# Start-up of the fused block: conditioning of the first two column blocks, the PE warm-up transposes and the lead matmuls

A Trainium2 kernel in Tile, reviewed for correctness before it was run.

## The reference

~~~python
import jax, jax.numpy as jnp
from jax import lax
import numpy as np
D_MODEL = 2048
BATCH = 1
SEQ = 256
DEPTH = 1
CHUNK = 64
CONV_W = 3
D_CONV = D_MODEL
N_HEADS = 16
N_KV_HEADS = 4
HEAD_DIM = 128
GROUP = N_HEADS // N_KV_HEADS
D_ATTN = N_HEADS * HEAD_DIM
D_KV = N_KV_HEADS * HEAD_DIM
IDX_HEADS = 16
IDX_DIM = 64
IDX_W_SCALE = (IDX_HEADS * IDX_DIM) ** -0.5
TOPK_MAX = 256
Q_BLOCK = 128
D_FF = 5632
ALPHA = (2.0 * DEPTH) ** 0.25
BETA = (8.0 * DEPTH) ** -0.25
LN_EPS = 1e-5
N_MOD = 6
_IN_SIZES = (D_CONV, D_CONV, D_CONV,
             D_ATTN, D_KV, D_KV,
             IDX_HEADS * IDX_DIM, IDX_DIM, IDX_HEADS,
             D_MODEL, D_MODEL)
D_IN = sum(_IN_SIZES)
kernel_name = "hybrid_shortconv_dsa_convffn_deepnorm_adaln"
def layer_norm(x, g, b):
    xf = x.astype(jnp.float32)
    mu = jnp.mean(xf, axis=-1, keepdims=True)
    var = jnp.mean(jnp.square(xf - mu), axis=-1, keepdims=True)
    y = (xf - mu) * lax.rsqrt(var + LN_EPS)
    return (y * g.astype(jnp.float32) + b.astype(jnp.float32)).astype(x.dtype)
def causal_dwconv(h, w):
    S = h.shape[1]
    hp = jnp.pad(h, ((0, 0), (CONV_W - 1, 0), (0, 0)))
    out = hp[:, 0:S] * w[0]
    for j in range(1, CONV_W):
        out = out + hp[:, j:j + S] * w[j]
    return out
def dsa_attention(q, k, v, q_idx, k_idx, w_idx):
    B, S = q.shape[0], q.shape[1]
    topk = min(TOPK_MAX, S // 4)
    nblk = S // Q_BLOCK
    key_pos = jnp.arange(S)
    f32 = jnp.float32
    k_idx32 = k_idx.astype(f32)
    def to_blocks(a):
        return jnp.swapaxes(a.reshape((B, nblk, Q_BLOCK) + a.shape[2:]), 0, 1)
    def block_fn(args):
        blk, qb, qib, wb = args
        q_pos = blk * Q_BLOCK + jnp.arange(Q_BLOCK)
        limit = (q_pos // CHUNK + 1) * CHUNK
        admissible = key_pos[None, :] < limit[:, None]
        dots = jnp.einsum('bqhd,bsd->bqhs', qib.astype(f32), k_idx32)
        score = jnp.einsum('bqh,bqhs->bqs', wb.astype(f32), jax.nn.relu(dots))
        score = jnp.where(admissible[None], score, -jnp.inf)
        _, sel = lax.top_k(score, topk)
        valid = sel < limit[None, :, None]
        ks = jax.vmap(lambda kb, ib: kb[ib])(k, sel)
        vs = jax.vmap(lambda vb, ib: vb[ib])(v, sel)
        qg = qb.reshape(B, Q_BLOCK, N_KV_HEADS, GROUP, HEAD_DIM)
        logits = jnp.einsum('bqngd,bqknd->bqngk', qg.astype(f32), ks.astype(f32)) * (HEAD_DIM ** -0.5)
        logits = jnp.where(valid[:, :, None, None, :], logits, -jnp.inf)
        p = jax.nn.softmax(logits, axis=-1)
        o = jnp.einsum('bqngk,bqknd->bqngd', p, vs.astype(f32))
        return o.reshape(B, Q_BLOCK, D_ATTN).astype(q.dtype)
    out = lax.map(block_fn, (jnp.arange(nblk), to_blocks(q), to_blocks(q_idx), to_blocks(w_idx)))
    return jnp.swapaxes(out, 0, 1).reshape(B, S, D_ATTN)
def setup_inputs(seed: int = 0) -> dict:
    key = jax.random.key(seed)
    ks = jax.random.split(key, 20)
    f32 = jnp.float32
    L = DEPTH
    def nrm(k, shape, scale):
        return jax.random.normal(k, shape, f32) * scale
    return {
        "x": nrm(ks[0], (BATCH, SEQ, D_MODEL), 1.0),
        "c": nrm(ks[1], (BATCH, D_MODEL), 1.0),
        "w_cond": nrm(ks[2], (L, D_MODEL, N_MOD * D_MODEL), 0.2 * D_MODEL ** -0.5),
        "b_cond": nrm(ks[3], (L, N_MOD * D_MODEL), 0.01),
        "w_in": nrm(ks[4], (L, D_MODEL, D_IN), D_MODEL ** -0.5),
        "conv_a": nrm(ks[5], (L, CONV_W, D_CONV), CONV_W ** -0.5),
        "idx_kn_g": 1.0 + nrm(ks[6], (L, IDX_DIM), 0.02),
        "idx_kn_b": nrm(ks[7], (L, IDX_DIM), 0.02),
        "w_a": nrm(ks[8], (L, D_CONV, D_MODEL), D_CONV ** -0.5),
        "w_b": nrm(ks[9], (L, D_ATTN, D_MODEL), D_ATTN ** -0.5),
        "w_o": nrm(ks[10], (L, D_MODEL, D_MODEL), BETA * D_MODEL ** -0.5),
        "ln1_g": 1.0 + nrm(ks[11], (L, D_MODEL), 0.02),
        "ln1_b": nrm(ks[12], (L, D_MODEL), 0.02),
        "w_up": nrm(ks[13], (L, D_MODEL, 2 * D_FF), D_MODEL ** -0.5),
        "conv_f": nrm(ks[14], (L, CONV_W, D_FF), CONV_W ** -0.5),
        "w_down": nrm(ks[15], (L, D_FF, D_MODEL), BETA * D_FF ** -0.5),
        "ln2_g": 1.0 + nrm(ks[16], (L, D_MODEL), 0.02),
        "ln2_b": nrm(ks[17], (L, D_MODEL), 0.02),
    }
def reference(x, c, w_cond, b_cond, w_in, conv_a, idx_kn_g, idx_kn_b, w_a, w_b, w_o,
              ln1_g, ln1_b, w_up, conv_f, w_down, ln2_g, ln2_b):
    B, S, D = x.shape
    offsets = [int(o) for o in np.cumsum(_IN_SIZES)[:-1]]
    c_act = jax.nn.silu(c)
    for l in range(DEPTH):
        mod = (jnp.einsum('bd,de->be', c_act, w_cond[l]) + b_cond[l])[:, None, :]
        sh_m, sc_m, g_m, sh_f, sc_f, g_f = jnp.split(mod, N_MOD, axis=-1)
        u = x * (1.0 + sc_m) + sh_m
        proj = jnp.einsum('bsd,de->bse', u, w_in[l])
        cb, cc, ch, q, k, v, qi, ki, wi, ga, gb = jnp.split(proj, offsets, axis=-1)
        y_a = cb * causal_dwconv(cc * ch, conv_a[l])
        ki = layer_norm(ki, idx_kn_g[l], idx_kn_b[l])
        y_b = dsa_attention(q.reshape(B, S, N_HEADS, HEAD_DIM),
                            k.reshape(B, S, N_KV_HEADS, HEAD_DIM),
                            v.reshape(B, S, N_KV_HEADS, HEAD_DIM),
                            qi.reshape(B, S, IDX_HEADS, IDX_DIM),
                            ki,
                            wi * IDX_W_SCALE)
        merged = (jax.nn.sigmoid(ga) * jnp.einsum('bsc,cd->bsd', y_a, w_a[l])
                  + jax.nn.sigmoid(gb) * jnp.einsum('bsc,cd->bsd', y_b, w_b[l]))
        mix_out = jnp.einsum('bsd,de->bse', merged, w_o[l])
        x = layer_norm(ALPHA * x + (1.0 + g_m) * mix_out, ln1_g[l], ln1_b[l])
        u = x * (1.0 + sc_f) + sh_f
        h_act, h_gate = jnp.split(jnp.einsum('bsd,df->bsf', u, w_up[l]), 2, axis=-1)
        h_act = causal_dwconv(h_act, conv_f[l])
        y = jnp.einsum('bsf,fd->bsd', jax.nn.gelu(h_act) * h_gate, w_down[l])
        x = layer_norm(ALPHA * x + (1.0 + g_f) * y, ln2_g[l], ln2_b[l])
    return x
_first_inputs = setup_inputs
def setup_inputs(seed=0):
    import zlib
    import numpy as np
    out = dict(_first_inputs(seed))
    spreads = {}
    factors = {'b_cond': 4.503,
     'idx_kn_g': 8.0,
     'idx_kn_b': 8.0,
     'ln1_g': 2.769,
     'ln1_b': 2.753,
     'ln2_g': 2.91,
     'ln2_b': 2.827}
    for name, (base, spread) in spreads.items():
        noise = np.random.default_rng([zlib.crc32(name.encode()), seed]).standard_normal(out[name].shape)
        drawn = base * np.exp(spread * noise) if base else spread * noise
        out[name] = __import__('jax').numpy.asarray(drawn.astype(out[name].dtype))
    for name, factor in factors.items():
        out[name] = (out[name] * factor).astype(out[name].dtype)
    return out
_narrow_inputs = setup_inputs
def setup_inputs(seed=0):
    out = dict(_narrow_inputs(seed))
    wider = {'idx_kn_g': 7.9, 'idx_kn_b': 9.12, 'ln2_g': 3.26, 'ln2_b': 3.27}
    for name, times in wider.items():
        mean = out[name].mean()
        out[name] = (mean + times * (out[name] - mean)).astype(out[name].dtype)
    return out
_drawn_inputs = setup_inputs
def setup_inputs(seed=0):
    import zlib
    import numpy as np
    out = dict(_drawn_inputs(seed))
    spreads = {}
    factors = {}
    for name, (base, spread) in spreads.items():
        noise = np.random.default_rng([zlib.crc32(name.encode()), seed]).standard_normal(out[name].shape)
        drawn = base * np.exp(spread * noise) if base else spread * noise
        out[name] = __import__('jax').numpy.asarray(drawn.astype(out[name].dtype))
    for name, factor in factors.items():
        out[name] = (out[name] * factor).astype(out[name].dtype)
    return out
~~~

## The kernel before

This version passed the check below.

Parts that the change does not touch are left out, as marked.

~~~python
from contextlib import ExitStack
import numpy as np
import concourse.bass as bass
import concourse.tile as tile
from concourse import mybir
from concourse._compat import with_exitstack
from concourse.masks import make_identity
F32 = mybir.dt.float32
F32R = mybir.dt.float32r
AF = mybir.ActivationFunctionType
ALU = mybir.AluOpType
AX = mybir.AxisListType
P = 128
D = 2048
S = 256
KB = D // P
NT = S // P
G4 = 4
DFF = 5632
NFF = DFF // P
FF1 = 24
HEADS, KVH, HD = 16, 4, 128
IH, IDIM = 16, 64
TOPK = 64
CHUNK = 64
EPS = 1e-5
ALPHA = 2.0 ** 0.25
LOGIT_SCALE = HD ** -0.5
IDX_SCALE = (IH * IDIM) ** -0.5
NEG = -3.0e38
TAKEN = -3.3e38
OFF = -1.0e37
NSEG = 16
SEGS = ((0, 2, 4, 10, 512), (0, 4, 10, 16, 512), (2, 4, 0, 10, 512), (4, 8, 0, 10, 512),
        (4, 8, 10, 16, 512), (8, 12, 10, 16, 512), (8, 16, 0, 8, 256), (8, 12, 8, 10, 512),
        (12, 16, 8, 16, 512))
AHEAD = 3
LOADS = 4
SMALL_BLOCKS = 6
WARM = (6, 8, 10)
SMALL = 10
C_B, C_C, C_H, C_Q, C_K, C_V, C_QI, C_KI, C_GA, C_GB = (
    0, 2048, 4096, 6144, 8192, 8704, 9216, 10240, 10320, 12368)
class Step:
    def __init__(self, src, mm, after, width, cond, hold, by_hand):
        self.src, self.mm, self.after, self.width = src, mm, after, width
        self.cond, self.hold, self.by_hand = cond, hold, by_hand
        self.r = self.w = None
        self.small = False
class Load:
    def __init__(self, src, width, use, small=False):
        self.src, self.width, self.use, self.small = src, width, use, small
@with_exitstack
def hybrid_block(ctx: ExitStack, tc: tile.TileContext, t, out):
    nc = tc.nc
    PSUM = bass.MemoryType.PSUM
    const = ctx.enter_context(tc.tile_pool(name="const", bufs=1))
    wts = ctx.enter_context(tc.tile_pool(name="wts", bufs=1))
    acts = ctx.enter_context(tc.tile_pool(name="acts", bufs=1))
    tmp = ctx.enter_context(tc.tile_pool(name="tmp", bufs=1))
    psum = ctx.enter_context(tc.tile_pool(name="psum", bufs=1, space=PSUM))
    stream = []
    def step(src, mm=None, after=None, width=D, cond=0.0, hold=None, by_hand=False):
        s = Step(src, mm, after, width, cond, hold, by_hand)
        stream.append(s)
        return s
    def do(f, *a):
        stream.append(lambda: f(*a))
    def mark():
        m = object()
        stream.append(m)
        return m
    def row(ap, n0, n):
        return bass.AP(tensor=ap.tensor, offset=ap.offset + n0, ap=[[0, P], [1, n]])
    def act(name, dt=F32):
        return acts.tile([P, G4, S], dt, tag="act", bufs=25, name=name)
    def rows_tile(name):
        return acts.tile([P, NT, 512], F32, tag="act", bufs=25, name=name)
    def t1k(name):
        return tmp.tile([P, S], F32, tag="t1k", bufs=5, name=name)
    def bank(name):
        return psum.tile([P, 512], F32, tag="mm", bufs=5, name=name)
    def abank(name):
        return psum.tile([P, 512], F32, tag="at", bufs=3, name=name)
    def raw(src, width=D):
        r = wts.tile([P, D], F32, tag="raw", bufs=LOADS, name="raw")
        nc.sync.dma_start(r[:, :width], src)
        return r
    def upper(s, r):
        n = s.width
        hi = wts.tile([P, D], F32R, tag="hi", bufs=4, name="hi")
        nc.scalar.copy(hi[:, :n], r[:, :n])
        s.r, s.w = r, (hi,)
    def lower(s):
        n, r, (hi,) = s.width, s.r, s.w
        lo = wts.tile([P, D], F32R, tag="lo", bufs=4, name="lo")
# ... lines 97 to 101 left out
    class Split:
        def __init__(self, name):
            self.name, self.tiles = name, []
        def pair(self, b):
            if b // 2 == len(self.tiles):
                self.tiles.append(acts.tile([P, 2, 2, S], F32R, tag="act", bufs=25, name=f"{self.name}{b}"))
# ... lines 108 to 113 left out
    def wstat(ps, w, x, m=P):
        hi, lo = w
        for k in range(KB):
            wh, wl = hi[:, k * m:(k + 1) * m], lo[:, k * m:(k + 1) * m]
            nc.tensor.matmul(ps, wh, x.both(k), start=k == 0, stop=k == KB - 1, skip_group_check=True)
            nc.tensor.matmul(ps[:, :S], wl, x.parts(k)[0], start=False, stop=k == KB - 1, skip_group_check=True)
    def total(dst, ps):
        nc.scalar.copy(dst, ps[:, S:])
        yield 2
        nc.vector.tensor_add(dst, dst, ps[:, :S])
    def xstat(ps, w, x, b0, n, first=False, last=False):
        s = slice(n * P, (n + 1) * P)
        hi, lo = w
        for i in range(G4):
            xh, xl = x.parts(b0 + i)
            o = slice(i * 512, (i + 1) * 512)
            a, z = first and i == 0, last and i == G4 - 1
            nc.tensor.matmul(ps, xh[:, s], hi[:, o], start=a, stop=False, skip_group_check=True)
            nc.tensor.matmul(ps, xh[:, s], lo[:, o], start=False, stop=False, skip_group_check=True)
            nc.tensor.matmul(ps, xl[:, s], hi[:, o], start=False, stop=z, skip_group_check=True)
    def xstat_halves(pair, w, x, b0, n, first=False, last=False):
        s = slice(n * P, (n + 1) * P)
        hi, lo = w
        for c, ps in enumerate(pair):
            for i in range(G4):
                xh, xl = x.parts(b0 + i)
                o = slice(i * 512 + c * 256, i * 512 + c * 256 + 256)
                nc.tensor.matmul(ps[:, :256], xh[:, s], hi[:, o], start=first and i == 0, stop=False,
                                 skip_group_check=True)
                nc.tensor.matmul(ps[:, :256], xh[:, s], lo[:, o], start=False, stop=False, skip_group_check=True)
                nc.tensor.matmul(ps[:, :256], xl[:, s], hi[:, o], start=False, stop=last and i == G4 - 1,
                                 skip_group_check=True)
            if last:
                yield c
    def row_of(cols, dst, g0=0):
        for g, x in enumerate(dst, g0):
            ps = abank("row")
            for i in range(4):
                k = 4 * g + i
                nc.tensor.transpose(ps[:, i * P:(i + 1) * P], cols[:, k:k + 1].to_broadcast([P, P]), ident)
            nc.scalar.copy(x, ps)
    def flat(x):
# ... lines 156 to 159 left out
    def beside(work, *a):
        do(lambda: spawn(work(*a)))
    def hop(phase):
        for threads in (ends_, sides):
# ... lines 164 to 173 left out
    const_mhalf = const.tile([P, 1], F32)
    c_col = const.tile([P, KB], F32)
    ident = const.tile([P, P], F32)
    c_b = tmp.tile([P, D], F32, tag="row", name="c_b")
    bcond = const.tile([P, 6, KB], F32)
    mod = const.tile([P, 6, KB], F32)
    half_sums = const.tile([P, 2, 2], F32)
    lead_sums = const.tile([P, 8], F32)
    conv_a = const.tile([P, KB, 3], F32)
    conv_f = const.tile([P, NFF, 3], F32)
    ln1 = const.tile([P, 2, KB], F32)
    idx_gb = const.tile([P, 2, 2], F32)
    mhalf = const_mhalf
    def dot(p, k):
        def use(r):
            nc.vector.scalar_tensor_tensor(
                r, r, 1.0, c_b, op0=ALU.mult, op1=ALU.mult, accum_out=mod[:, p, k:k + 1])
            if p > 1 and k == KB - 1:
                nc.vector.tensor_add(mod[:, p], mod[:, p], bcond[:, p])
        return Load(t["w_cond"][p * KB + k], D, use)
    later = [(p, k) for p in (2, 3, 4, 5) for k in range(KB)]
    def conditioned(p):
        stream.append(p)
    def later_dot():
        return dot(*later.pop(0))
    u = Split("u")
    xt = {}
    def xload(g, a=0, b=G4):
        if g not in xt:
            xt[g] = act(f"xt{g}")
        nc.sync.dma_start(xt[g][:, a:b], t["x_t"][g][:, a:b])
    def modulate(k):
        g, i = divmod(k, G4)
# ... lines 207 to 210 left out
        if k > 0:
            nc.scalar.activation(x, x, AF.Identity, scale=scale, bias=shift)
            nc.gpsimd.tensor_sub(lo, x, hi.bitcast(F32))
    def half_dot(p, k, h):
        def use(r):
            nc.vector.scalar_tensor_tensor(
                r, r, 1.0, c_b[:, h * 1024:(h + 1) * 1024], op0=ALU.mult, op1=ALU.mult,
                accum_out=half_sums[:, p, h:h + 1])
        return Load(t["w_cond"][p * KB + k][:, h * 1024:(h + 1) * 1024], 1024, use, True)
    def half_sum(k):
        nc.vector.tensor_add(half_sums[:, :, 0], half_sums[:, :, 0], bcond[:, :2, k])
        nc.vector.tensor_add(mod[:, :2, k], half_sums[:, :, 0], half_sums[:, :, 1])
    def modulated(k):
        g, i = divmod(k, G4)
        small = k < SMALL_BLOCKS
        items = [half_dot(p, k, h) for p in range(2) for h in range(2)] if small else [dot(0, k), dot(1, k)]
        if i == 2 and g < 3:
            items.insert(0, lambda: xload(g + 1))
# ... lines 229 to 231 left out
        def end():
            if small:
                half_sum(k)
            else:
                nc.vector.tensor_add(mod[:, :2, k], mod[:, :2, k], bcond[:, :2, k])
            spawn(make())
        return items + [end]
# ... lines 239 to 244 left out
    def seg_blocks(ps, w, k, i, n, c, first, last):
        hi, lo = w
        xh, xl = u.parts(k)
        a = slice(i * n + c * P, i * n + (c + 1) * P)
        nc.tensor.matmul(ps, hi[:, a], xh, start=first, stop=False, skip_group_check=True)
        nc.tensor.matmul(ps, hi[:, a], xl, start=False, stop=False, skip_group_check=True)
        nc.tensor.matmul(ps, lo[:, a], xh, start=False, stop=last, skip_group_check=True)
    def seg_tokens(ps, w, k0, k1, n, first=True, last=True):
        hi, lo = w
        for m in range(NT):
            s = slice(m * P, (m + 1) * P)
            for k in range(k0, k1):
                xh, xl = u.parts(k)
                a = slice((k - k0) * n, (k - k0 + 1) * n)
                nc.tensor.matmul(ps[m], xh[:, s], hi[:, a], start=first and k == k0, stop=False)
                nc.tensor.matmul(ps[m], xh[:, s], lo[:, a], start=False, stop=False)
                nc.tensor.matmul(ps[m], xl[:, s], hi[:, a], start=False, stop=last and k == k1 - 1)
    def seg_unit(sg, u, half, w, ps, first, last):
        k0, k1, _, _, n = SEGS[sg]
# ... lines 264 to 284 left out
    def blocks(to):
        items = [x for k in range(made[0], to) for x in modulated(k)]
        made[0] = max(to, made[0])
        return items
    def segments(sgs, u0, u1, to=0, late=1, each=None, then=None):
        n = SEGS[sgs[0]][4]
        units = [(u, h) for u in range(u0, u1) for h in ((None,) if n == 512 else (0, 1))]
        items, n0, at = blocks(to), 0, 0
        for i, (u, half) in enumerate(units):
            ps = []
            for sg in sgs:
# ... lines 296 to 298 left out
                        ps += [bank("s") for _ in range(n // 256)]
                    seg_unit(sg, u, half, w, ps, sg == sgs[0], sg == sgs[-1])
                def after(u=u, half=half, ps=ps):
                    seg_end(u, half, ps, SEGS[sgs[0]][0] == 0)
                    if then:
                        then(u)
                    return
                    yield
                j = u - ua if half is None else 2 * (u - ua) + half
                x = step(t[f"w_s{sg}"][j], mm, after if sg == sgs[-1] else None, (k1 - k0) * n)
                x.small = sg == 0
                at += 1
                n1 = len(items) * at // (len(units) * len(sgs) - late)
                stream.extend(items[n0:n1])
                n0 = n1
            if each:
                each(i)
    lead_ps = []
    def lead_mm(k, w):
        hi, lo = w
        for j in range(4):
            if k == 0:
                lead_ps.append([(bank if 2 * j + i < 5 else abank)("lead") for i in range(2)])
            ps = lead_ps[j]
            a = slice(j * 512, (j + 1) * 512)
            if j in by_token:
                seg_tokens(ps, (hi[:, a], lo[:, a]), k, k + 1, 512, k == 0, k == 1)
                continue
            for c in range(4):
                seg_blocks(ps[c // 2][:, c % 2 * S:(c % 2 + 1) * S], w, k, j, 512, c,
                           k == 0 and c % 2 == 0, k == 1)
    def lead_split(r, w, j):
        a = slice(j * 512, (j + 1) * 512)
        nc.scalar.copy(w[0][:, a], r[:, a])
        nc.vector.tensor_sub(w[1][:, a], r[:, a], w[0][:, a].bitcast(F32))
    def first():
        nc.sync.dma_start(c_col, t["c"])
        nc.scalar.activation(c_col, c_col, AF.Silu)
        make_identity(nc, ident)
        nc.vector.memset(mhalf, -0.5)
        nc.vector.memset(idx_gb, 0.0)
        ct = flat(act("cond"))
        cond = {(p, h): flat(act("cond")) for p, h in ((0, 0), (1, 0), (1, 1))}
        pieces = [(0, 0, 0, 1024), (1, 0, 0, 1024), (1, 1, 0, 512), (1, 1, 512, 1024)]
        for i, (p, h, a, b) in enumerate(pieces):
            if i == 1:
                nc.sync.dma_start(ct, t["w_c0"])
            nc.sync.dma_start(cond[p, h][:, a:b], t["w_cond"][p * KB][:, h * 1024 + a:h * 1024 + b])
        r = wts.tile([P, D], F32, tag="raw", bufs=LOADS, name="raw")
        nc.sync.dma_start(r[:, :512], t["w_l"][0][:, :512])
        xload(0, 0, 1)
        nc.sync.dma_start(bcond, t["b_cond"])
        for j in range(1, 4):
            nc.sync.dma_start(r[:, j * 512:(j + 1) * 512], t["w_l"][0][:, j * 512:(j + 1) * 512])
        xload(0, 1, G4)
        warm, cs = bank("warm"), bank("cond")
        def keep_warm(n, x):
            for _ in range(n):
                nc.tensor.transpose(warm[:, :P], x, ident)
        keep_warm(WARM[0], ident)
        for g in range(4):
            ps = (bank if g == 3 else abank)("row")
            for i in range(4):
                nc.tensor.transpose(ps[:, i * P:(i + 1) * P],
                                    c_col[:, 4 * g + i:4 * g + i + 1].to_broadcast([P, P]), ident)
            (nc.vector.tensor_copy if g % 2 else nc.scalar.copy)(c_b[:, g * 512:(g + 1) * 512], ps)
        keep_warm(WARM[1], ident)
        for k in range(8):
            nc.tensor.matmul(cs[:, :1], ct[:, k * P:(k + 1) * P], c_col[:, 8 + k:9 + k], start=k == 0, stop=k == 7)
        keep_warm(WARM[2], cond[1, 1][:, -P:])
        shift = lead_sums[:, 5:6]
        nc.scalar.copy(shift, cs[:, :1])
        for i, (p, h, a, b) in enumerate(pieces):
            x = cond[p, h][:, a:b]
            nc.vector.scalar_tensor_tensor(
                x, x, 1.0, c_b[:, h * 1024 + a:h * 1024 + b], op0=ALU.mult, op1=ALU.mult,
                accum_out=lead_sums[:, i:i + 1])
        nc.gpsimd.tensor_scalar_add(bcond[:, 1:3], bcond[:, 1:3], 1.0)
        nc.gpsimd.tensor_scalar_add(bcond[:, 4:], bcond[:, 4:], 1.0)
        nc.gpsimd.tensor_add(shift, shift, bcond[:, 0, 0:1])
        nc.vector.tensor_add(lead_sums[:, 4:5], lead_sums[:, 2:3], lead_sums[:, 3:4])
        nc.vector.tensor_add(mod[:, :2, 0], lead_sums[:, :2], lead_sums[:, 5:3:-1])
        nc.vector.tensor_add(mod[:, 1:2, 0], mod[:, 1:2, 0], bcond[:, 1, 0:1])
        w = [[wts.tile([P, D], F32R, tag=x, bufs=4, name=x) for x in ("hi", "lo")] for _ in range(2)]
        nc.scalar.copy(w[0][0][:, :512], r[:, :512])
        modulate(0)
        x, (xh, xl) = xt[0][:, 0, :], u.parts(0)
        xm = t1k("xm")
        nc.vector.tensor_scalar(xm, x, mod[:, 1, 0:1], mod[:, 0, 0:1], op0=ALU.mult, op1=ALU.add)
        nc.gpsimd.tensor_sub(w[0][1][:, :512], r[:, :512], w[0][0][:, :512].bitcast(F32))
        nc.vector.tensor_sub(xl, xm, xh.bitcast(F32))
        leads.extend([r, w])
    leads = []
    def second():
        r, w = leads[:2]
        for j in range(1, 4):
            lead_split(r, w[0], j)
        lead_mm(0, w[0])
    def third(q):
        w = leads[1]
        modulate(1)
        for j in range(4):
            lead_split(q, w[1], j)
        lead_mm(1, w[1])
    def lead_ends():
        for j in range(4):
            for h in range(2):
                nc.scalar.copy(flat(dst[j])[:, h * 512:(h + 1) * 512], lead_ps[j][h])
    def constants():
        nc.sync.dma_start(conv_a, t["conv_a"])
        nc.sync.dma_start(conv_f, t["conv_f"])
        nc.sync.dma_start(ln1, t["ln1_cols"])
        for j in range(2):
            nc.sync.dma_start(idx_gb[64 * j:64 * j + 64, j, :], t["idx_gb"])
    do(first)
    do(second)
    stream.extend(half_dot(p, 1, h) for p in range(2) for h in range(2))
    do(half_sum, 1)
    stream.append(Load(t["w_l"][1], D, third))
    stream.extend(["split", "split"])
    stream.extend(blocks(3))
    do(lead_ends)
    segments((0,), 4, 10, 4, 2)
    do(constants)
    segments((1,), 10, 16, 8, 1)
    segments((2, 3), 0, 10, 12)
    def conv3(dst, x, w):
        for j in (1, 2):
            nc.vector.scalar_tensor_tensor(
                dst[:, j:], x[:, :S - j], w[:, 2 - j:3 - j], dst[:, j:], op0=ALU.mult, op1=ALU.add)
    off = []
    def rstd(dst, var):
        nc.vector.tensor_scalar_add(dst, var, EPS)
        nc.gpsimd.tensor_tensor(dst, dst, mhalf, op=ALU.pow)
    def indexer():
        yield 3
        zz = tmp.tile([P, NT, 2, P], F32, tag="rl", bufs=3, name="zz")
        nc.vector.memset(zz, 0.0)
        kiT = tmp.tile([P, 2, S], F32, tag="kiT", name="kiT")
        wi = tmp.tile([P, NT, IH], F32, tag="wi", name="wi")
        ps = abank("kwT")
        for n in range(NT):
            nc.tensor.transpose(ps[:, n * 256:n * 256 + 80], kw[:80, n * P:(n + 1) * P], ident[:80, :80])
        yield 1
        mvs, rss = [], []
        for n in range(NT):
            pn = ps[:, n * 256:n * 256 + 80]
            nc.scalar.activation(wi[:, n, :], pn[:, 64:80], AF.Copy, scale=IDX_SCALE)
            st = tmp.tile([P, 6], F32, tag="st6", bufs=2, name="st")
            mv = tmp.tile([P, 2], F32, tag="mv", bufs=2, name="mv")
            rs = tmp.tile([P, 1], F32, tag="rs", bufs=2, name="rs")
            nc.vector.bn_stats(st, pn[:, :64])
            nc.vector.bn_aggr(mv, st)
            rstd(rs, mv[:, 1:2])
            mvs.append(mv)
            rss.append(rs)
        yield 2
        for n in range(NT):
            for j in range(2):
                nc.vector.tensor_scalar(
                    zz[:, n, j, 64 * j:64 * j + 64], ps[:, n * 256:n * 256 + 64], mvs[n][:, 0:1], rss[n],
# ... lines 460 to 463 left out
        for j in range(2):
            for n in range(NT):
                a = slice(j * S + n * P, j * S + (n + 1) * P)
                nc.tensor.transpose(pz[:, a], zz[:, n, j, :], ident)
        yield 1
        for j in range(2):
# ... lines 470 to 475 left out
        for n in range(NT):
            nk = (n + 1) * P
            per = 512 // nk
            sc = tmp.tile([P, S], F32, tag="sc", bufs=2, name="sc")[:, :nk]
            for h0 in range(0, IH, 2 * per):
                pd = []
                for h1 in (h0, h0 + per):
                    pd.append(abank("dots"))
                    for i in range(per):
                        h = h1 + i
                        nc.tensor.matmul(
                            pd[-1][:, i * nk:(i + 1) * nk], qi[h // 8][:, h // 2 % 4, n * P:(n + 1) * P],
                            kiT[:, h % 2, :nk], start=True, stop=True)
                yield 1
                rls = []
                for ps in pd:
                    rls.append(tmp.tile([P, 512], F32, tag="rl", bufs=3, name="rl"))
# ... lines 493 to 504 left out
        for n in range(NT):
# ... lines 506 to 509 left out
            m8 = tmp.tile([P, 8], F32, tag="m8", bufs=2, name="m8")
# ... lines 511 to 518 left out
    def attend(g, n):
# ... lines 520 to 526 left out
        for h0 in range(0, 4, per):
            pl.append(abank("lg"))
            for i in range(per):
                nc.tensor.matmul(
                    pl[-1][:, i * nk:(i + 1) * nk], q[g][:, h0 + i, n * P:(n + 1) * P],
                    kT[:, g, :nk], start=True, stop=True)
        yield 1
        for ps, h0 in zip(pl, range(0, 4, per)):
# ... lines 535 to 537 left out
        mx = tmp.tile([P, 4], F32, tag="mx", bufs=2, name="mx")
        nc.vector.tensor_reduce(mx, lg, axis=AX.X, op=ALU.max, negate=True)
        yield 2
        sm = tmp.tile([P, 4], F32, tag="sm", bufs=2, name="sm")
# ... lines 542 to 550 left out
        for k in range(n + 1):
            pt.append(abank("pT"))
            for i in range(4):
                nc.tensor.transpose(pt[-1][:, i * P:(i + 1) * P], lg[:, i, k * P:(k + 1) * P], ident)
        yield 1
        pTs = []
        for ps in pt:
            pTs.append(tmp.tile([P, 512], F32, tag="rl", bufs=3, name="pT"))
# ... lines 559 to 561 left out
        for k, pT in enumerate(pTs):
            nc.tensor.matmul(po, vt[:, k, g * P:(g + 1) * P], pT, start=k == 0, stop=k == n)
        yield 1
        nc.scalar.copy(o[g][:, :, n * P:(n + 1) * P], po.rearrange("p (a b) -> p a b", a=4))
    def attention():
        while len(off) < NT:
            yield 1
        for g in range(KVH):
            for n in range(NT):
                spawn(attend(g, n))
                for _ in range(2 + n):
                    yield 1
    segments((4, 5), 10, 16, 16, 3)
    kws = []
    def kw_mm(w):
# ... lines 577 to 580 left out
    def meanwhile(j):
# ... lines 582 to 584 left out
        if j == 3:
            do(lambda: ends_.append([qi_there(), 1]))
    def qi_there():
        scored[0] = 1
        return
        yield
    segments((6,), 0, 8, each=meanwhile)
    cv = []
    def convolve(g):
# ... lines 594 to 596 left out
        for h in range(2):
            yield 3
            pt = bank("pz")
            for i in range(2):
                for n in range(NT):
                    c = (2 * h + i) * P
                    nc.tensor.transpose(pt[:, i * S + n * P:i * S + (n + 1) * P], cc[g][:, n, c:c + P], ident)
            yield 1
            for i in range(2):
# ... lines 606 to 611 left out
    def pair_done(u):
        if u % 2:
            spawn(convolve((u - 8) // 2))
    segments((7, 8), 8, 10, then=pair_done)
    segments((8,), 10, 16, then=pair_done)
    ya = Split("ya")
    for j in range(KB):
# ... lines 619 to 622 left out
        def after(j=j, ps=ps):
# ... lines 624 to 630 left out
            nc.vector.tensor_sub(lo, y, hi.bitcast(F32))
        step(t["w_in"][j], mm, after, cond=0.1)
    def columns(name, w, c, x, each):
        ps = []
        for g in range(4):
            def mm(w, g=g):
                if g == 0:
                    ps.extend([bank(name), bank(name)])
                for n in range(NT):
                    xstat(ps[n], w, x, g * G4, n, g == 0, g == 3)
            def after():
# ... lines 642 to 644 left out
                yield
            step(t[w][c * 4 + g], mm, after if g == 3 else None, cond=0.75)
    def gated(c, x, gate, w, m):
        sg = []
# ... lines 649 to 667 left out
    def merged(c):
# ... lines 669 to 673 left out
        for h in range(2):
            for i in range(2):
                for n in range(NT):
                    b = (2 * h + i) * P
                    nc.tensor.transpose(pts[h][:, i * S + n * P:i * S + (n + 1) * P], m[:, n, b:b + P], ident)
        yield 1
        for h in range(2):
# ... lines 681 to 692 left out
    ab = const.tile([P, 2, KB], F32)
    st = tmp.tile([P, NT, 8, 6], F32, tag="stats", bufs=1, name="st1")
    u2 = Split("u2")
    def gate_rows():
        gm.extend(flat(x)[:, h * 512:(h + 1) * 512] for x in (act("gm"), act("gm")) for h in range(2))
        row_of(mod[:, 2, :], gm)
    def residual(c):
# ... lines 700 to 709 left out
    def moments(st, n):
        mv = tmp.tile([P, 2], F32, tag="mv", bufs=2, name="mv")
        rs = tmp.tile([P, 1], F32, tag="rs", bufs=2, name="rs")
# ... lines 713 to 715 left out
    def offset(mean, rs):
        off = tmp.tile([P, 1], F32, tag="nmr", bufs=2, name="nmr")
# ... lines 718 to 756 left out
    def modulated2(n, g, ps):
        x = tmp.tile([P, G4, P], F32, tag="rl", bufs=3, name="u2")
# ... lines 759 to 780 left out
    def up_hi(j, k, n):
        hi = firsts[j].w[0]
        y = fp[j].rearrange("p (a b) -> p a b", a=2)[:, :, n * P:(n + 1) * P]
        nc.tensor.matmul(y, hi[:, k * P:(k + 1) * P], u2.pair(k)[:, k % 2, :, n * P:(n + 1) * P],
                         start=k == 0 and n == 0, stop=False, skip_group_check=True)
    def up_lo(j, k):
        lo = firsts[j].w[1]
        nc.tensor.matmul(fp[j][:, :S], lo[:, k * P:(k + 1) * P], u2.parts(k)[0], start=False, stop=k == KB - 1,
                         skip_group_check=True)
    saved = {}
    def first_norm():
# ... lines 792 to 800 left out
    def first_norm2():
# ... lines 802 to 804 left out
        xs = [modulated2(0, g, pts[g]) for g in range(1)]
        halves = xstat_halves(po[1:], ends[2].w, mg, 3 * G4, 1, False, True)
        for g in range(4):
            if g == 2:
# ... lines 809 to 812 left out
            for h in range(2):
                hi = upper2(0, g, xs[g], h)
                if 2 * g + h < 7:
                    lower2(0, g, xs[g], h, hi, nc.gpsimd)
        last = hi
        next(halves)
# ... lines 819 to 822 left out
        normed(1, rs, off1, (2, 3))
        fp.extend([bank("ha"), bank("hg")])
        for k in range(KB):
            for j in range(2):
# ... lines 827 to 851 left out
        for j in (1, 2):
            for k in range(KB):
                up_lo(j, k)
    stream.append(Load(firsts[0].src, D, lambda r: (upper(firsts[0], r), lower(firsts[0]))))
    do(first_norm)
    for s_ in firsts[1:]:
        stream.append(Load(s_.src, D, lambda r, s_=s_: upper(s_, r)))
    do(first_norm2)
    normed_mark = mark()
    stream.append("split")
    lnr = {}
    def ln_load(c):
        gr = lnr[c] = rows_tile("lnrow")
        nc.sync.dma_start(gr[:, 0, :], row(t["ln1_g"], c * 512, 512))
        nc.sync.dma_start(gr[:, 1, :], row(t["ln1_b"], c * 512, 512))
    def ln_apply(c):
        gr = lnr[c]
        for n in range(NT):
            nc.gpsimd.tensor_mul(v[c][:, n, :], v[c][:, n, :], gr[:, 0, :])
            nc.gpsimd.tensor_add(v[c][:, n, :], v[c][:, n, :], gr[:, 1, :])
    st2 = tmp.tile([P, NT, 8, 6], F32, tag="stats2", bufs=1, name="st2")
    gf, ln2 = [], []
    def output(n):
# ... lines 875 to 878 left out
        for c in range(4):
            y = v[c][:, n, :]
            nc.vector.scalar_tensor_tensor(y, y, rs, ln2[c][:, 1, :], op0=ALU.mult, op1=ALU.add)
            nc.sync.dma_start(out[n * P:(n + 1) * P, c * 512:(c + 1) * 512], y)
    def channel(h, f, f0, hold):
        pa, pg, y = [], [], []
# ... lines 885 to 911 left out
        if f == 0:
            do(lambda: (pa.append(fp[0]), pg.append(fp[1]), spawn(after_a(), ends_)))
            second_g.append(after_g)
        elif f == 1:
            do(lambda: (pa.append(fp[2]), spawn(after_a(), ends_)))
            step(t["w_up"][NFF + f], mm_g, after_g, cond=0.37, hold=hold)
            do(lambda: spawn(second_g[0](), ends_))
        else:
            step(t["w_up"][f], mm_a, after_a, cond=0.37, hold=hold)
            step(t["w_up"][NFF + f], mm_g, after_g, cond=0.37, hold=hold)
    second_g = []
    def down_rows(c, n, p, half, a0=0, a1=512):
        a = slice(a0, a1)
        x = v[c][:, n, a]
        y = tmp.tile([P, 512], F32, tag="rl", bufs=3, name="yd")[:, :a1 - a0]
# ... lines 927 to 933 left out
    def second_gate():
        row_ = tmp.tile([P, D], F32, tag="row", name="gf")
        gf.extend(row_[:, g * 512:(g + 1) * 512] for g in range(4))
        row_of(mod[:, 5, :], gf)
    def ln2_load(c):
        ln2.append(rows_tile("ln2"))
        nc.sync.dma_start(ln2[c][:, 0, :], row(t["ln2_g"], c * 512, 512))
        nc.sync.dma_start(ln2[c][:, 1, :], row(t["ln2_b"], c * 512, 512))
    for half, (f0, f1) in enumerate(((0, FF1), (FF1, NFF))):
        h = Split(f"h{half}")
        for f in range(f0, f1):
            channel(h, f, f0, normed_mark)
            if half == 0 and f in (4, 7, 10, 13):
                do(ln_load, (f - 4) // 3)
            if half == 0 and f in (6, 9, 12, 15):
                do(ln_apply, (f - 6) // 3)
        if half == 0:
            conditioned(5)
            do(second_gate)
        else:
            for c in range(4):
                do(ln2_load, c)
        ng = (f1 - f0) // G4
        for c in range(4):
# ... lines 958 to 970 left out
            if final:
                last = [step(t["w_down"][c * (NFF // G4) + f0 // G4 + g]) for g in range(ng - 3, ng)]
                def finish(pm=pm, h=h, ng=ng):
# ... lines 974 to 980 left out
                    output(1)
                do(finish)
    steps = [s for s in stream if isinstance(s, Step)]
    order, passed, at, credit = [], set(), 0, 0.0
    split_to = {upper: 0, lower: 0}
    def split_next(part, to):
        while split_to[part] < min(to, len(steps)):
# ... lines 988 to 990 left out
            if not x.by_hand:
                order.append(Load(x.src, x.width, lambda r, x=x: upper(x, r), x.small) if part is upper
                             else lambda x=x: lower(x))
            split_to[part] += 1
    for s in stream:
        if isinstance(s, int):
            while later and later[0][0] <= s:
# ... lines 998 to 1001 left out
        elif not isinstance(s, Step):
            if isinstance(s, Load) or callable(s):
                order.append(s)
            else:
                passed.add(s)
        else:
# ... lines 1008 to 1011 left out
            if later:
                credit += s.cond
                if credit >= 1.0:
                    credit -= 1.0
# ... lines 1016 to 1020 left out
            if s.after:
                order.append(lambda s=s: spawn(s.after(), ends_))
    loads = [x for x in order if isinstance(x, Load)]
    begun, used, held = {}, 0, {False: 0, True: 0}
    def small(src, width):
        r = flat(act("raw"))
        nc.sync.dma_start(r[:, :width], src)
        return r
    with tc.manual_schedule():
        for x in order:
            if not isinstance(x, Load):
                x()
                continue
            for i in range(used, min(used + 12, len(loads))):
                y = loads[i]
                if i not in begun and held[y.small] < (SMALL if y.small else LOADS - 1 + (used > 0)):
                    held[y.small] += 1
                    begun[i] = small(y.src, y.width) if y.small else raw(y.src, y.width)
            held[x.small] -= 1
            used += 1
            x.use(begun.pop(used - 1))
def _columns(w):
    k, n = w.shape
    return np.ascontiguousarray(w.reshape(k // P, P, n // P, P).transpose(2, 1, 0, 3)).reshape(n // P, P, k)
def _rows(w):
    k, n = w.shape
    w = w.reshape(k // 512, 4, P, n // 512, 512).transpose(3, 0, 2, 1, 4)
    return np.ascontiguousarray(w).reshape(n // 512 * (k // 512), P, 2048)
def _segment(w, k0, k1, u0, u1, n):
    w = w[k0 * P:k1 * P, u0 * 512:u1 * 512].reshape(k1 - k0, P, -1, n).transpose(2, 1, 0, 3)
    return np.ascontiguousarray(w).reshape(w.shape[0], P, (k1 - k0) * n)
def _layout(a):
    x, w_in = a["x"][0], a["w_in"][0]
    both = np.stack([w_in[:, C_C:C_H].reshape(D, 4, 512), w_in[:, C_H:C_Q].reshape(D, 4, 512)], 2)
    seg = np.concatenate([w_in[:, a:b] for a, b in (
        (C_QI, C_KI), (C_K, C_V), (C_V, C_QI), (C_Q, C_K))] + [both.reshape(D, 2 * D)], 1)
    return {
        "x": x.reshape(NT, P, D).transpose(1, 0, 2),
        "x_t": x.T.reshape(KB // G4, G4, P, S).transpose(0, 2, 1, 3),
        "c": a["c"].reshape(KB, P).T,
        "w_cond": a["w_cond"][0].T.reshape(6 * KB, P, D),
        "b_cond": a["b_cond"][0].reshape(6, KB, P).transpose(2, 0, 1),
        "w_c0": a["w_cond"][0][D // 2:, :P].reshape(8, P, P).transpose(1, 0, 2).reshape(P, 8 * P),
        "w_l": seg[:2 * P, :D].reshape(2, P, D),
        "w_in": _columns(w_in[:, :C_C]),
        "w_g": _rows(w_in[:, C_GA:]),
        "w_ki": w_in[:, C_KI:C_KI + 80].reshape(KB, P, 80).transpose(1, 0, 2).reshape(P, KB * 80),
        **{f"w_s{i}": _segment(seg, *g) for i, g in enumerate(SEGS)},
        "conv_a": a["conv_a"][0].reshape(3, KB, P).transpose(2, 1, 0),
        "idx_gb": np.stack([a["idx_kn_g"][0], a["idx_kn_b"][0]], 1),
        "w_a": _rows(a["w_a"][0]),
        "w_b": _rows(a["w_b"][0]),
        "w_o": _rows(a["w_o"][0]),
        "ln1_cols": np.stack([a["ln1_g"][0], a["ln1_b"][0]]).reshape(2, KB, P).transpose(2, 0, 1),
        "ln1_g": a["ln1_g"][0],
        "ln1_b": a["ln1_b"][0],
        "w_up": _columns(a["w_up"][0]),
        "conv_f": a["conv_f"][0].reshape(3, NFF, P).transpose(2, 1, 0),
        "w_down": _rows(a["w_down"][0]),
        "ln2_g": a["ln2_g"][0],
        "ln2_b": a["ln2_b"][0],
    }
def build(shapes):
    import concourse.bacc as bacc
    nc = bacc.Bacc("TRN2", target_bir_lowering=False, num_devices=1, dynamic_dma_scratch_size=512)
    t = {n: nc.dram_tensor(f"in_{n}", list(s), F32, kind="ExternalInput").ap() for n, s in shapes.items()}
    out = nc.dram_tensor("out", [S, D], F32, kind="ExternalOutput").ap()
    with tile.TileContext(nc, schedule_with_timeline_sim=True) as tc:
        hybrid_block(tc, t, out)
    return nc
def kernel(**inputs):
    from concourse.bass_utils import run_bass_kernel_spmd
    arrays = {n: np.ascontiguousarray(v) for n, v in _layout({k: np.asarray(v) for k, v in inputs.items()}).items()}
    nc = build({n: v.shape for n, v in arrays.items()})
    r = run_bass_kernel_spmd(nc, [{f"in_{n}": v for n, v in arrays.items()}], core_ids=[0])
    return r.results[0]["out"].reshape(1, S, D)
~~~

## The change

The change shortens the start of the kernel. Half of the second block's shift dot product moves from VectorE to eight small TensorE matmuls, as the first block already did, with both weight slices packed into `w_c01`. The bias load and its `+1.0` adds go to the front, the first low-part subtraction moves from GpSimd to VectorE, and the warm-up transposes are redistributed, with a fresh group just before the second lead matmul, so that the PE clock stays up.

~~~diff
--- before.py
+++ after.py
@@ -36,9 +36,9 @@
         (12, 16, 8, 16, 512))
 AHEAD = 3
 LOADS = 4
 SMALL_BLOCKS = 6
-WARM = (6, 8, 10)
+WARM = (6, 8, 18, 8)
 SMALL = 10
 C_B, C_C, C_H, C_Q, C_K, C_V, C_QI, C_KI, C_GA, C_GB = (
     0, 2048, 4096, 6144, 8192, 8704, 9216, 10240, 10320, 12368)
 class Step:
@@ -331,24 +331,26 @@
         a = slice(j * 512, (j + 1) * 512)
         nc.scalar.copy(w[0][:, a], r[:, a])
         nc.vector.tensor_sub(w[1][:, a], r[:, a], w[0][:, a].bitcast(F32))
     def first():
+        make_identity(nc, ident)
         nc.sync.dma_start(c_col, t["c"])
+        nc.sync.dma_start(bcond, t["b_cond"])
         nc.scalar.activation(c_col, c_col, AF.Silu)
-        make_identity(nc, ident)
+        nc.gpsimd.tensor_scalar_add(bcond[:, 1:3], bcond[:, 1:3], 1.0)
+        nc.gpsimd.tensor_scalar_add(bcond[:, 4:], bcond[:, 4:], 1.0)
         nc.vector.memset(mhalf, -0.5)
         nc.vector.memset(idx_gb, 0.0)
         ct = flat(act("cond"))
         cond = {(p, h): flat(act("cond")) for p, h in ((0, 0), (1, 0), (1, 1))}
         pieces = [(0, 0, 0, 1024), (1, 0, 0, 1024), (1, 1, 0, 512), (1, 1, 512, 1024)]
         for i, (p, h, a, b) in enumerate(pieces):
             if i == 1:
-                nc.sync.dma_start(ct, t["w_c0"])
+                nc.sync.dma_start(ct, t["w_c01"][0])
             nc.sync.dma_start(cond[p, h][:, a:b], t["w_cond"][p * KB][:, h * 1024 + a:h * 1024 + b])
         r = wts.tile([P, D], F32, tag="raw", bufs=LOADS, name="raw")
         nc.sync.dma_start(r[:, :512], t["w_l"][0][:, :512])
         xload(0, 0, 1)
-        nc.sync.dma_start(bcond, t["b_cond"])
         for j in range(1, 4):
             nc.sync.dma_start(r[:, j * 512:(j + 1) * 512], t["w_l"][0][:, j * 512:(j + 1) * 512])
         xload(0, 1, G4)
         warm, cs = bank("warm"), bank("cond")
@@ -364,18 +366,17 @@
             (nc.vector.tensor_copy if g % 2 else nc.scalar.copy)(c_b[:, g * 512:(g + 1) * 512], ps)
         keep_warm(WARM[1], ident)
         for k in range(8):
             nc.tensor.matmul(cs[:, :1], ct[:, k * P:(k + 1) * P], c_col[:, 8 + k:9 + k], start=k == 0, stop=k == 7)
-        keep_warm(WARM[2], cond[1, 1][:, -P:])
+        keep_warm(1, cond[1, 1][:, -P:])
+        keep_warm(WARM[2], ident)
         shift = lead_sums[:, 5:6]
         nc.scalar.copy(shift, cs[:, :1])
         for i, (p, h, a, b) in enumerate(pieces):
             x = cond[p, h][:, a:b]
             nc.vector.scalar_tensor_tensor(
                 x, x, 1.0, c_b[:, h * 1024 + a:h * 1024 + b], op0=ALU.mult, op1=ALU.mult,
                 accum_out=lead_sums[:, i:i + 1])
-        nc.gpsimd.tensor_scalar_add(bcond[:, 1:3], bcond[:, 1:3], 1.0)
-        nc.gpsimd.tensor_scalar_add(bcond[:, 4:], bcond[:, 4:], 1.0)
         nc.gpsimd.tensor_add(shift, shift, bcond[:, 0, 0:1])
         nc.vector.tensor_add(lead_sums[:, 4:5], lead_sums[:, 2:3], lead_sums[:, 3:4])
         nc.vector.tensor_add(mod[:, :2, 0], lead_sums[:, :2], lead_sums[:, 5:3:-1])
         nc.vector.tensor_add(mod[:, 1:2, 0], mod[:, 1:2, 0], bcond[:, 1, 0:1])
@@ -384,19 +385,27 @@
         modulate(0)
         x, (xh, xl) = xt[0][:, 0, :], u.parts(0)
         xm = t1k("xm")
         nc.vector.tensor_scalar(xm, x, mod[:, 1, 0:1], mod[:, 0, 0:1], op0=ALU.mult, op1=ALU.add)
-        nc.gpsimd.tensor_sub(w[0][1][:, :512], r[:, :512], w[0][0][:, :512].bitcast(F32))
         nc.vector.tensor_sub(xl, xm, xh.bitcast(F32))
-        leads.extend([r, w])
+        nc.vector.tensor_sub(w[0][1][:, :512], r[:, :512], w[0][0][:, :512].bitcast(F32))
+        leads.extend([r, w, keep_warm, cs])
     leads = []
     def second():
         r, w = leads[:2]
         for j in range(1, 4):
             lead_split(r, w[0], j)
         lead_mm(0, w[0])
+    def second_col(r):
+        cs = leads[3]
+        for k in range(8):
+            nc.tensor.matmul(cs[:, :1], r[:, k * P:(k + 1) * P], c_col[:, 8 + k:9 + k], start=k == 0, stop=k == 7)
+    def second_sum():
+        nc.vector.tensor_copy(half_sums[:, 0, 1:2], leads[3][:, :1])
+        half_sum(1)
     def third(q):
         w = leads[1]
+        leads[2](WARM[3], ident)
         modulate(1)
         for j in range(4):
             lead_split(q, w[1], j)
         lead_mm(1, w[1])
@@ -411,17 +420,19 @@
         for j in range(2):
             nc.sync.dma_start(idx_gb[64 * j:64 * j + 64, j, :], t["idx_gb"])
     do(first)
     do(second)
-    stream.extend(half_dot(p, 1, h) for p in range(2) for h in range(2))
-    do(half_sum, 1)
+    stream.append(half_dot(0, 1, 0))
+    stream.append(Load(t["w_c01"][1], 1024, second_col, True))
+    stream.extend(half_dot(1, 1, h) for h in range(2))
+    do(second_sum)
     stream.append(Load(t["w_l"][1], D, third))
     stream.extend(["split", "split"])
     stream.extend(blocks(3))
     do(lead_ends)
     segments((0,), 4, 10, 4, 2)
     do(constants)
-    segments((1,), 10, 16, 8, 1)
+    segments((1,), 10, 16, 8, 2)
     segments((2, 3), 0, 10, 12)
     def conv3(dst, x, w):
         for j in (1, 2):
             nc.vector.scalar_tensor_tensor(
@@ -1059,9 +1070,9 @@
         "x_t": x.T.reshape(KB // G4, G4, P, S).transpose(0, 2, 1, 3),
         "c": a["c"].reshape(KB, P).T,
         "w_cond": a["w_cond"][0].T.reshape(6 * KB, P, D),
         "b_cond": a["b_cond"][0].reshape(6, KB, P).transpose(2, 0, 1),
-        "w_c0": a["w_cond"][0][D // 2:, :P].reshape(8, P, P).transpose(1, 0, 2).reshape(P, 8 * P),
+        "w_c01": a["w_cond"][0][D // 2:, :2 * P].reshape(8, P, 2, P).transpose(2, 1, 0, 3).reshape(2, P, 8 * P),
         "w_l": seg[:2 * P, :D].reshape(2, P, D),
         "w_in": _columns(w_in[:, :C_C]),
         "w_g": _rows(w_in[:, C_GA:]),
         "w_ki": w_in[:, C_KI:C_KI + 80].reshape(KB, P, 80).transpose(1, 0, 2).reshape(P, KB * 80),
~~~

## The check

The check is the build for the chip, then a run in the instruction-level simulator with its race detector on. The run must end, and the outputs must be finite and agree with the reference within bounds. The ways it can end:

A. it passes
B. a data race: two accesses to the same memory (SBUF, PSUM or DRAM) that nothing orders, a PSUM bank conflict among them
C. a semaphore race: a wait that different increments can meet, or an increment or clear that is not ordered with a wait and can change what the wait sees
D. deadlock or hang: instructions wait on each other for ever, whether the build finds the cycle, the simulator stops, or the run times out
E. NaN or inf turns up in an output or on the way
F. wrong values: finite, but they differ from the reference by more than the check allows
G. a read of memory that was never written or still holds another tile's data, or an access out of bounds
H. the build refuses the kernel: no space, an operand or instruction that the hardware rules do not allow, or a check of the builder such as low-precision accumulation
I. the chip stops the program with an error

## The review, before the run

**PSUM slots in the lead phase (least trusted).** The helpers are `bank` (tag `mm`, `bufs=5`) and `abank` (tag `at`, `bufs=3`). Each tile is `[P, 512]` fp32, which is one 2 KiB bank, so the two tags take all eight banks that the Trainium skill's page "PSUM — Partial Sum Buffer" gives per partition.

`lead_mm(0, …)` creates eight accumulators with `(bank if 2 * j + i < 5 else abank)("lead")`: five of `mm` and three of `at`. All of them stay live until `lead_ends`, because `lead_mm(1, …)` adds to them.

Before the change, `warm`, `cs` and the `g == 3` row tile had their last use inside `first()`. All five `mm` slots were therefore free when `second()` reached `lead_mm(0, w[0])`.

After it, `leads.extend([r, w, keep_warm, cs])` carries two of these tiles onward:
- `cs` is written in `second_col` and read in `second_sum`.
- `warm` is written by `leads[2](WARM[3], ident)` in `third`.

Both come after `do(second)` in the stream. At `lead_mm(0)`, `mm` therefore holds `warm` and `cs`, and 5 − 2 = 3 slots remain for five lead tiles. Lead tiles 0, 1 and 2 fit. Tile 3 (`j == 1`, `i == 1`) needs a slot that only the release of `warm` or `cs` can give.

`cs` is released after `second_sum`, which reads what the matmuls of `second_col` write, and these follow `lead_mm(0)` on TensorE. `warm` is released after the transposes in `third`, also on TensorE and later still. The blocked matmul waits for instructions queued behind it on the same engine. Tile 4 has the same problem. The `at` tag does not help, since the lead uses all three of its slots.

Reordering could dissolve this. `second_col` depends only on a load and on `c_col`, and the warm transposes depend only on `ident`, so neither needs a lead result. However, everything is emitted under `with tc.manual_schedule():`, and the kernel fixes its own order with `spawn`, `hop` and `held`. If that context keeps program order, the cycle is real and the build finds it. This assumption carries most of the uncertainty.

**`w_c01` layout.** The reshape `(8, P, 2, P)` with `transpose(2, 1, 0, 3)` gives `[j, p, kb, m]`. Slice `[1]` holds columns P to 2P, rows 1024 and up. It pairs with `c_col[:, 8 + k]`, so the contraction is right. Slice `[0]` equals the old `w_c0`.

**Sums for block 1.** `half_dot(0, 1, 0)` fills `half_sums[:, 0, 0]`, `second_sum` fills `[:, 0, 1]`, and the two remaining half dots fill row 1. Every element that `half_sum(1)` reads is written first.

**`cs` reuse as data.** The new group begins with `start=k == 0` and comes after the scalar copy to `shift` in program order. Its values would be correct.

**Bias.** The load precedes both GpSimd adds, and each range still gets `+1.0` once. Every reader comes later.

**Moved subtraction.** `w[0][1][:, :512]` has the same operands on VectorE and is written before `lead_mm(0)`.

**SBUF slots.** The small load of `w_c01[1]` replaces one small half-dot load of the same 1024 width, so the `act` and `SMALL` counts do not change.

**`late` from 1 to 2.** This only shifts the pacing of block items. The slice bound may exceed the list length, which is harmless.

**Semaphores and bank collisions.** Tile generates the waits, and the change adds no manual semaphore.

**Numerics.** The second half of the dot product becomes an fp32 PE accumulation, as block 0 already had.

Chances: A 16%, B 1%, C 1%, D 74%, E 1%, F 2%, G 2%, H 3%, I 0%.

Forecast: D

## The result

The version deadlocked.

~~~text
DeadlockException: Deadlock detected!
Tile lead_240 (needed by I-247, InstMatmult from kernel.py::249) is waiting for a slot of tag 'mm' of pool 'psum' (bufs=5); all of that tag's slots are held by cond_133, lead_225, lead_226, lead_239, warm_132.
Tile raw_418 (needed by I-419, InstDMACopy from kernel.py::87) is waiting for a slot of tag 'raw' (without tag= or offset=, a tile's tag is its name) of pool 'wts' (bufs=4); all of that tag's slots are held by raw_283, raw_394, raw_402, raw_405.
If the tiles on a line above must be live at the same time, raise bufs= for their tag or give some of them another tag.
  line 1105, in kernel: nc = build({n: v.shape for n, v in arrays.items()})
  line 1099, in build: with tile.TileContext(nc, schedule_with_timeline_sim=True) as tc:
~~~

## The repair

A later version passed the same check. Against the failing version:

~~~diff
--- before.py
+++ after.py
@@ -31,19 +31,19 @@
 TAKEN = -3.3e38
 OFF = -1.0e37
 NSEG = 16
 SEGS = ((0, 2, 4, 10, 512), (0, 4, 10, 16, 512), (2, 4, 0, 10, 512), (4, 8, 0, 10, 512),
         (4, 8, 10, 16, 512), (8, 12, 10, 16, 512), (8, 16, 0, 8, 256), (8, 12, 8, 10, 512),
         (12, 16, 8, 16, 512))
 AHEAD = 3
 LOADS = 4
 SMALL_BLOCKS = 6
-WARM = (6, 8, 18, 8)
+WARM = (6, 8, 18)
 SMALL = 10
 C_B, C_C, C_H, C_Q, C_K, C_V, C_QI, C_KI, C_GA, C_GB = (
     0, 2048, 4096, 6144, 8192, 8704, 9216, 10240, 10320, 12368)
 class Step:
     def __init__(self, src, mm, after, width, cond, hold, by_hand):
         self.src, self.mm, self.after, self.width = src, mm, after, width
         self.cond, self.hold, self.by_hand = cond, hold, by_hand
         self.r = self.w = None
         self.small = False
@@ -326,32 +326,32 @@
                 continue
             for c in range(4):
                 seg_blocks(ps[c // 2][:, c % 2 * S:(c % 2 + 1) * S], w, k, j, 512, c,
                            k == 0 and c % 2 == 0, k == 1)
     def lead_split(r, w, j):
         a = slice(j * 512, (j + 1) * 512)
         nc.scalar.copy(w[0][:, a], r[:, a])
         nc.vector.tensor_sub(w[1][:, a], r[:, a], w[0][:, a].bitcast(F32))
     def first():
+        nc.sync.dma_start(c_col, t["c"])
+        nc.scalar.activation(c_col, c_col, AF.Silu)
+        nc.sync.dma_start(bcond, t["b_cond"])
         make_identity(nc, ident)
-        nc.sync.dma_start(c_col, t["c"])
-        nc.sync.dma_start(bcond, t["b_cond"])
-        nc.scalar.activation(c_col, c_col, AF.Silu)
         nc.gpsimd.tensor_scalar_add(bcond[:, 1:3], bcond[:, 1:3], 1.0)
         nc.gpsimd.tensor_scalar_add(bcond[:, 4:], bcond[:, 4:], 1.0)
         nc.vector.memset(mhalf, -0.5)
         nc.vector.memset(idx_gb, 0.0)
         ct = flat(act("cond"))
         cond = {(p, h): flat(act("cond")) for p, h in ((0, 0), (1, 0), (1, 1))}
         pieces = [(0, 0, 0, 1024), (1, 0, 0, 1024), (1, 1, 0, 512), (1, 1, 512, 1024)]
         for i, (p, h, a, b) in enumerate(pieces):
             if i == 1:
-                nc.sync.dma_start(ct, t["w_c01"][0])
+                nc.sync.dma_start(ct, t["w_c0"])
             nc.sync.dma_start(cond[p, h][:, a:b], t["w_cond"][p * KB][:, h * 1024 + a:h * 1024 + b])
         r = wts.tile([P, D], F32, tag="raw", bufs=LOADS, name="raw")
         nc.sync.dma_start(r[:, :512], t["w_l"][0][:, :512])
         xload(0, 0, 1)
         for j in range(1, 4):
             nc.sync.dma_start(r[:, j * 512:(j + 1) * 512], t["w_l"][0][:, j * 512:(j + 1) * 512])
         xload(0, 1, G4)
         warm, cs = bank("warm"), bank("cond")
         def keep_warm(n, x):
@@ -382,62 +382,52 @@
         nc.vector.tensor_add(mod[:, 1:2, 0], mod[:, 1:2, 0], bcond[:, 1, 0:1])
         w = [[wts.tile([P, D], F32R, tag=x, bufs=4, name=x) for x in ("hi", "lo")] for _ in range(2)]
         nc.scalar.copy(w[0][0][:, :512], r[:, :512])
         modulate(0)
         x, (xh, xl) = xt[0][:, 0, :], u.parts(0)
         xm = t1k("xm")
         nc.vector.tensor_scalar(xm, x, mod[:, 1, 0:1], mod[:, 0, 0:1], op0=ALU.mult, op1=ALU.add)
         nc.vector.tensor_sub(xl, xm, xh.bitcast(F32))
         nc.vector.tensor_sub(w[0][1][:, :512], r[:, :512], w[0][0][:, :512].bitcast(F32))
-        leads.extend([r, w, keep_warm, cs])
+        leads.extend([r, w])
     leads = []
     def second():
         r, w = leads[:2]
         for j in range(1, 4):
             lead_split(r, w[0], j)
         lead_mm(0, w[0])
-    def second_col(r):
-        cs = leads[3]
-        for k in range(8):
-            nc.tensor.matmul(cs[:, :1], r[:, k * P:(k + 1) * P], c_col[:, 8 + k:9 + k], start=k == 0, stop=k == 7)
-    def second_sum():
-        nc.vector.tensor_copy(half_sums[:, 0, 1:2], leads[3][:, :1])
-        half_sum(1)
     def third(q):
         w = leads[1]
-        leads[2](WARM[3], ident)
         modulate(1)
         for j in range(4):
             lead_split(q, w[1], j)
         lead_mm(1, w[1])
     def lead_ends():
         for j in range(4):
             for h in range(2):
                 nc.scalar.copy(flat(dst[j])[:, h * 512:(h + 1) * 512], lead_ps[j][h])
     def constants():
         nc.sync.dma_start(conv_a, t["conv_a"])
         nc.sync.dma_start(conv_f, t["conv_f"])
         nc.sync.dma_start(ln1, t["ln1_cols"])
         for j in range(2):
             nc.sync.dma_start(idx_gb[64 * j:64 * j + 64, j, :], t["idx_gb"])
     do(first)
     do(second)
-    stream.append(half_dot(0, 1, 0))
-    stream.append(Load(t["w_c01"][1], 1024, second_col, True))
-    stream.extend(half_dot(1, 1, h) for h in range(2))
-    do(second_sum)
+    stream.extend(half_dot(p, 1, h) for p in range(2) for h in range(2))
+    do(half_sum, 1)
     stream.append(Load(t["w_l"][1], D, third))
     stream.extend(["split", "split"])
     stream.extend(blocks(3))
     do(lead_ends)
     segments((0,), 4, 10, 4, 2)
     do(constants)
-    segments((1,), 10, 16, 8, 2)
+    segments((1,), 10, 16, 8)
     segments((2, 3), 0, 10, 12)
     def conv3(dst, x, w):
         for j in (1, 2):
             nc.vector.scalar_tensor_tensor(
                 dst[:, j:], x[:, :S - j], w[:, 2 - j:3 - j], dst[:, j:], op0=ALU.mult, op1=ALU.add)
     off = []
     def rstd(dst, var):
         nc.vector.tensor_scalar_add(dst, var, EPS)
         nc.gpsimd.tensor_tensor(dst, dst, mhalf, op=ALU.pow)
@@ -1065,19 +1055,19 @@
     both = np.stack([w_in[:, C_C:C_H].reshape(D, 4, 512), w_in[:, C_H:C_Q].reshape(D, 4, 512)], 2)
     seg = np.concatenate([w_in[:, a:b] for a, b in (
         (C_QI, C_KI), (C_K, C_V), (C_V, C_QI), (C_Q, C_K))] + [both.reshape(D, 2 * D)], 1)
     return {
         "x": x.reshape(NT, P, D).transpose(1, 0, 2),
         "x_t": x.T.reshape(KB // G4, G4, P, S).transpose(0, 2, 1, 3),
         "c": a["c"].reshape(KB, P).T,
         "w_cond": a["w_cond"][0].T.reshape(6 * KB, P, D),
         "b_cond": a["b_cond"][0].reshape(6, KB, P).transpose(2, 0, 1),
-        "w_c01": a["w_cond"][0][D // 2:, :2 * P].reshape(8, P, 2, P).transpose(2, 1, 0, 3).reshape(2, P, 8 * P),
+        "w_c0": a["w_cond"][0][D // 2:, :P].reshape(8, P, P).transpose(1, 0, 2).reshape(P, 8 * P),
         "w_l": seg[:2 * P, :D].reshape(2, P, D),
         "w_in": _columns(w_in[:, :C_C]),
         "w_g": _rows(w_in[:, C_GA:]),
         "w_ki": w_in[:, C_KI:C_KI + 80].reshape(KB, P, 80).transpose(1, 0, 2).reshape(P, KB * 80),
         **{f"w_s{i}": _segment(seg, *g) for i, g in enumerate(SEGS)},
         "conv_a": a["conv_a"][0].reshape(3, KB, P).transpose(2, 1, 0),
         "idx_gb": np.stack([a["idx_kn_g"][0], a["idx_kn_b"][0]], 1),
         "w_a": _rows(a["w_a"][0]),
         "w_b": _rows(a["w_b"][0]),
~~~

## Which parts matter

Each of these was run through the same check:

- only the part of the repair at lines 40 to 40 (from `WARM = (6, 8, 18, 8)`) of the failing version: was refused by the build ("IndexError: tuple index out of range /   line 1105, in kernel: nc = build({n: v.shape for n, v in arrays.items()}) /   line 1100, in build: hybrid_block(tc, t, out)")
- only the part of the repair at lines 335 to 338 (from `make_identity(nc, ident)`) of the failing version: deadlocked, as before
- only the part of the repair at lines 424 to 427 (from `stream.append(half_dot(0, 1, 0))`) of the failing version: deadlocked, as before
- the repair without its part at lines 40 to 40 (from `WARM = (6, 8, 18, 8)`) of the failing version: passed the check
- the repair without its part at lines 335 to 338 (from `make_identity(nc, ident)`) of the failing version: passed the check
- the repair without its part at lines 398 to 407 (from `def second_col(r):`) of the failing version: was refused by the build ("IndexError: list index out of range /   line 1103, in kernel: nc = build({n: v.shape for n, v in arrays.items()}) /   line 1098, in build: hybrid_block(tc, t, out)")

## Why

The fault is a shortage of PSUM slots in tag `mm`, made by keeping two `mm` tiles alive across the lead matmuls. `first()` takes them with `warm, cs = bank("warm"), bank("cond")`. `leads.extend([r, w, keep_warm, cs])` then lets later code use them: `second_col` writes `cs`, `second_sum` reads it, and `leads[2](WARM[3], ident)` in `third` writes `warm`.

Code order settles who waits for whom. `do(second)` comes first and contains `lead_mm(0, w[0])`. The load for `second_col`, then `do(second_sum)`, then the load for `third` come after it. A slot is released only after the last access to its tile, so neither `warm` nor `cs` can be released until work that stands behind `lead_mm(0)`.

The count follows from `(bank if 2 * j + i < 5 else abank)("lead")`. Five lead tiles want `mm`, and all must stay live for `lead_mm(1, …)` and `lead_ends`. `mm` has `bufs=5`; with `warm` and `cs` held, three slots are left. Two lead tiles are taken at `j == 0` and one at `j == 1`. The second tile of `j == 1`, fourth in order, finds nothing.

The message shows this state: `lead_240` waits while `cond_133, lead_225, lead_226, lead_239, warm_132` hold the five slots. It names line 249, the first matmul of `seg_blocks`. That matmul is on TensorE, and so are the later matmuls of `second_col` and the transposes of `third`. They stand behind it in the order emitted under `tc.manual_schedule()`, so the cycle closes.

The second line of the message, `raw_418`, looks like a consequence. The repair changes no `raw` allocation or `LOADS`, yet the repaired version passes. A likely chain runs through VectorE, where later uses of `raw` stand behind the copy in `second_sum`, which needs `cs`. No run isolates that chain.

The repair drops `keep_warm` and `cs` from `leads`, deletes `second_col` and `second_sum`, deletes the transposes in `third`, and restores the four half dots with `do(half_sum, 1)`. The last uses of `warm` and `cs` are again in `first()`, before the lead tiles, so all five `mm` slots come free. This cures the fault, at the price of the two optimisations.

The runs of parts sharpen this:
- Restoring only the stream lines (424 to 427) removes every later use of `cs`, yet it deadlocked. `warm` alone is therefore enough: four slots for five lead tiles.
- By the same count `cs` alone should also deadlock (not run).
- Restoring only `WARM` gave `tuple index out of range`, because `third` still read `WARM[3]`. The repair without its `WARM` part passed.
- The repair without lines 398 to 407 gave `list index out of range`, because `third` still used `leads[2]`.
- The reorder at lines 335 to 338 is unrelated: alone it deadlocked, and the repair without it passed.

The `w_c01` and `w_c0` layouts and the `late` argument of `segments` have no part in the slot count, but neither was run apart.

Raising `bufs` for `mm`, as the message suggests, does not fit: 5 + 3 one-bank tiles already fill the eight banks. Issuing both extra pieces of TensorE work, and the copy that reads `cs`, before `do(second)` should also free the slots (not run).

## On a chip

The build stops, so no program reaches a chip. If the ten tiles that must be live together were forced into PSUM, two would share banks with lead accumulators, and the transposes or the `start` matmul would spoil partial sums with no error. This rests on the code's count and on the eight banks and `first_mm` clearing rule of the Trainium skill's page "PSUM — Partial Sum Buffer"; no run shows it.

## The review in hindsight

The review was right in both letter and cause. The deciding step was to follow `leads.extend([r, w, keep_warm, cs])` to the later uses and set them against `lead_mm(0)` in stream order. From that came "5 − 2 = 3 slots remain for five lead tiles" and the claim that tile 3, counted from zero, would be the one to wait. The message bears this out: three lead tiles hold slots and `lead_240` is the fourth.

The stated doubt, whether reordering could move the later TensorE work ahead, was tied to `tc.manual_schedule()`. The deadlock shows that no such move rescued the build.

One point is left open. The review rightly says tile 3 needs a slot "that only the release of `warm` or `cs` can give", but it does not say that either tile alone is enough to block the five. The run that restored only the stream lines settles this for `warm`. The review did not foresee the `raw` line of the message, which does not affect the forecast.

## What to carry to other kernels

When a change hands a scratch tile or a helper closure to a later phase, recount the slots of its tag at the busiest point in between, because the tile now lives until its new last use. If that use stands behind an allocation that needs the slot, on the same engine and in a fixed order, the build deadlocks; here one extra live tile was enough. Add up the PSUM tags before following advice to raise `bufs`: five and three one-bank tiles already fill the eight banks.
